# Feed-forward weight combinations: the third sum moved from Vector to GpSimd inside the loop, with separate semaphores for the third and fourth sums

A Trainium2 kernel in raw Bass, reviewed for correctness before it was run.

## The reference

~~~python
import math
import jax, jax.numpy as jnp
from jax import lax
import numpy as np
D_MODEL = 1024
BATCH = 1
SEQ = 512
DEPTH = 2
CHUNK = 64
N_MIXERS = 4
Q_BLOCK = 128
EPS = 1e-6
NEG_INF = -1e30
CONV_WIDTH = 3
MLA_HEADS = 16
MLA_Q_LORA = 256
MLA_KV_LORA = 256
MLA_NOPE = 64
MLA_ROPE = 32
MLA_V = 64
ROPE_THETA = 10000.0
GMLP_BLOCK = 128
GMLP_HALF = 2 * D_MODEL
GMLP_GROUPS = 8
GMLP_GC = GMLP_HALF // GMLP_GROUPS
SWA_WINDOW = 128
WIN_CHUNKS = SWA_WINDOW // CHUNK
WIN_KEYS = WIN_CHUNKS * CHUNK
SWA_Q_HEADS = 16
SWA_KV_HEADS = 4
SWA_GROUP = SWA_Q_HEADS // SWA_KV_HEADS
SWA_HD = 64
REL_BUCKETS = 32
REL_MAX_DIST = 128
FFN_HIDDEN = ((8 * D_MODEL + 3 * 256 - 1) // (3 * 256)) * 256
kernel_name = "hybrid_chunk_causal_interleaved_trunk"
def n_layers_of(m):
    return len(range(m, DEPTH, N_MIXERS))
def rms_norm(x, g):
    xf = x.astype(jnp.float32)
    y = xf * lax.rsqrt(jnp.mean(xf * xf, axis=-1, keepdims=True) + EPS)
    return (y * g.astype(jnp.float32)).astype(x.dtype)
def layer_norm(x, g, b):
    xf = x.astype(jnp.float32)
    mu = jnp.mean(xf, axis=-1, keepdims=True)
    xc = xf - mu
    y = xc * lax.rsqrt(jnp.mean(xc * xc, axis=-1, keepdims=True) + EPS)
    return (y * g.astype(jnp.float32) + b.astype(jnp.float32)).astype(x.dtype)
def rope_tables(seq, dim):
    inv = ROPE_THETA ** (-jnp.arange(0, dim, 2, dtype=jnp.float32) / dim)
    ang = jnp.arange(seq, dtype=jnp.float32)[:, None] * inv[None, :]
    return jnp.cos(ang), jnp.sin(ang)
def apply_rope(x, cos, sin):
    x1, x2 = jnp.split(x.astype(jnp.float32), 2, axis=-1)
    return jnp.concatenate([x1 * cos - x2 * sin, x2 * cos + x1 * sin], axis=-1).astype(x.dtype)
def t5_bucket(rel):
    half = REL_BUCKETS // 2
    max_exact = half // 2
    ret = jnp.where(rel > 0, half, 0)
    n = jnp.abs(rel)
    nf = jnp.maximum(n, 1).astype(jnp.float32)
    large = max_exact + (jnp.log(nf / max_exact) / math.log(REL_MAX_DIST / max_exact)
                         * (half - max_exact)).astype(jnp.int32)
    large = jnp.minimum(large, half - 1)
    return ret + jnp.where(n < max_exact, n, large)
def short_conv_mixer(h, w_in, conv_w, w_out):
    b_gate, c_gate, xt = jnp.split(h @ w_in, 3, axis=-1)
    z = c_gate * xt
    conv = lax.conv_general_dilated(
        z, conv_w[:, None, :], window_strides=(1,), padding=[(CONV_WIDTH - 1, 0)],
        dimension_numbers=('NWC', 'WIO', 'NWC'), feature_group_count=D_MODEL)
    return (b_gate * conv) @ w_out
def mla_mixer(h, w_dq, q_g, w_uq, w_dkv, kv_g, w_ukv, w_o):
    bsz, s, _ = h.shape
    cq = rms_norm(h @ w_dq, q_g)
    q = (cq @ w_uq).reshape(bsz, s, MLA_HEADS, MLA_NOPE + MLA_ROPE)
    q_nope, q_rope = q[..., :MLA_NOPE], q[..., MLA_NOPE:]
    ckv = h @ w_dkv
    c_kv = rms_norm(ckv[..., :MLA_KV_LORA], kv_g)
    kv = (c_kv @ w_ukv).reshape(bsz, s, MLA_HEADS, MLA_NOPE + MLA_V)
    k_nope, v = kv[..., :MLA_NOPE], kv[..., MLA_NOPE:]
    cos, sin = rope_tables(s, MLA_ROPE)
    q_rope = apply_rope(q_rope, cos[:, None, :], sin[:, None, :])
    k_rope = apply_rope(ckv[..., MLA_KV_LORA:], cos, sin)
    scale = (MLA_NOPE + MLA_ROPE) ** -0.5
    pos = jnp.arange(s)
    outs = []
    for j in range(s // Q_BLOCK):
        q0, q1 = j * Q_BLOCK, (j + 1) * Q_BLOCK
        kend = q1
        logits = (jnp.einsum('bqhd,bkhd->bhqk', q_nope[:, q0:q1], k_nope[:, :kend])
                  + jnp.einsum('bqhr,bkr->bhqk', q_rope[:, q0:q1], k_rope[:, :kend]))
        logits = logits.astype(jnp.float32) * scale
        mask = (pos[None, :kend] // CHUNK) <= (pos[q0:q1, None] // CHUNK)
        logits = jnp.where(mask[None, None], logits, NEG_INF)
        p = jax.nn.softmax(logits, axis=-1).astype(v.dtype)
        outs.append(jnp.einsum('bhqk,bkhd->bqhd', p, v[:, :kend]))
    o = jnp.concatenate(outs, axis=1).reshape(bsz, s, MLA_HEADS * MLA_V)
    return o @ w_o
def gmlp_mixer(h, w_in, ln_g, ln_b, w_s, b_s, w_out):
    bsz, s, _ = h.shape
    uv = jax.nn.gelu(h @ w_in)
    u, v = uv[..., :GMLP_HALF], uv[..., GMLP_HALF:]
    v = layer_norm(v, ln_g, ln_b)
    v = v.reshape(bsz, s // GMLP_BLOCK, GMLP_BLOCK, GMLP_GROUPS, GMLP_GC)
    t = jnp.arange(GMLP_BLOCK)
    mask = (t[None, :] // CHUNK) <= (t[:, None] // CHUNK)
    ws = jnp.where(mask[None], w_s, jnp.zeros_like(w_s))
    z = jnp.einsum('gts,bnsgc->bntgc', ws, v) + b_s.T[None, None, :, :, None]
    return (u * z.reshape(bsz, s, GMLP_HALF)) @ w_out
def window_keys(t):
    nc = t.shape[1]
    tp = jnp.concatenate([jnp.zeros_like(t[:, :WIN_CHUNKS - 1]), t], axis=1)
    return jnp.concatenate([tp[:, w:w + nc] for w in range(WIN_CHUNKS)], axis=2)
def swa_sink_mixer(h, w_qkv, sinks, w_o, rel_bias):
    bsz, s, _ = h.shape
    nc = s // CHUNK
    qkv = h @ w_qkv
    qw, kvw = SWA_Q_HEADS * SWA_HD, SWA_KV_HEADS * SWA_HD
    q = qkv[..., :qw].reshape(bsz, nc, CHUNK, SWA_KV_HEADS, SWA_GROUP, SWA_HD)
    k = qkv[..., qw:qw + kvw].reshape(bsz, nc, CHUNK, SWA_KV_HEADS, SWA_HD)
    v = qkv[..., qw + kvw:].reshape(bsz, nc, CHUNK, SWA_KV_HEADS, SWA_HD)
    kw, vw = window_keys(k), window_keys(v)
    logits = jnp.einsum('bcqhgd,bckhd->bchgqk', q, kw).astype(jnp.float32) * SWA_HD ** -0.5
    qi = jnp.arange(CHUNK)
    kj = jnp.arange(WIN_KEYS)
    rel = kj[None, :] - (WIN_CHUNKS - 1) * CHUNK - qi[:, None]
    bias = rel_bias[t5_bucket(rel)].astype(jnp.float32)
    bias = bias.transpose(2, 0, 1).reshape(SWA_KV_HEADS, SWA_GROUP, CHUNK, WIN_KEYS)
    logits = logits + bias[None, None]
    key_chunk = jnp.arange(nc)[:, None] - (WIN_CHUNKS - 1) + kj[None, :] // CHUNK
    valid = key_chunk >= 0
    logits = jnp.where(valid[None, :, None, None, None, :], logits, NEG_INF)
    sink = jnp.broadcast_to(
        sinks.astype(jnp.float32).reshape(SWA_KV_HEADS, SWA_GROUP)[None, None, :, :, None, None],
        logits.shape[:-1] + (1,))
    p = jax.nn.softmax(jnp.concatenate([logits, sink], axis=-1), axis=-1)[..., :-1]
    o = jnp.einsum('bchgqk,bckhd->bcqhgd', p.astype(vw.dtype), vw)
    return o.reshape(bsz, s, qw) @ w_o
def swiglu_ffn(h, w_gate, w_up, w_down):
    return (jax.nn.silu(h @ w_gate) * (h @ w_up)) @ w_down
def setup_inputs(seed: int = 0) -> dict:
    key = jax.random.key(seed)
    ks = iter(jax.random.split(key, 40))
    f32 = jnp.float32
    def w(shape, fan_in):
        return jax.random.normal(next(ks), shape, f32) * fan_in ** -0.5
    def gain(shape):
        return 1.0 + 0.05 * jax.random.normal(next(ks), shape, f32)
    na, nb, ncm, nd = (n_layers_of(m) for m in range(N_MIXERS))
    d = D_MODEL
    return {
        "x": jax.random.normal(next(ks), (BATCH, SEQ, d), f32),
        "norm_mix_g": gain((DEPTH, d)),
        "norm_ffn_g": gain((DEPTH, d)),
        "ffn_w_gate": w((DEPTH, d, FFN_HIDDEN), d),
        "ffn_w_up": w((DEPTH, d, FFN_HIDDEN), d),
        "ffn_w_down": w((DEPTH, FFN_HIDDEN, d), FFN_HIDDEN),
        "final_norm_g": gain((d,)),
        "rel_bias": 0.5 * jax.random.normal(next(ks), (REL_BUCKETS, SWA_Q_HEADS), f32),
        "conv_w_in": w((na, d, 3 * d), d),
        "conv_w": w((na, CONV_WIDTH, d), CONV_WIDTH),
        "conv_w_out": w((na, d, d), d),
        "mla_w_dq": w((nb, d, MLA_Q_LORA), d),
        "mla_q_norm_g": gain((nb, MLA_Q_LORA)),
        "mla_w_uq": w((nb, MLA_Q_LORA, MLA_HEADS * (MLA_NOPE + MLA_ROPE)), MLA_Q_LORA),
        "mla_w_dkv": w((nb, d, MLA_KV_LORA + MLA_ROPE), d),
        "mla_kv_norm_g": gain((nb, MLA_KV_LORA)),
        "mla_w_ukv": w((nb, MLA_KV_LORA, MLA_HEADS * (MLA_NOPE + MLA_V)), MLA_KV_LORA),
        "mla_w_o": w((nb, MLA_HEADS * MLA_V, d), MLA_HEADS * MLA_V),
        "gmlp_w_in": w((ncm, d, 2 * GMLP_HALF), d),
        "gmlp_ln_g": gain((ncm, GMLP_HALF)),
        "gmlp_ln_b": 0.02 * jax.random.normal(next(ks), (ncm, GMLP_HALF), f32),
        "gmlp_w_s": w((ncm, GMLP_GROUPS, GMLP_BLOCK, GMLP_BLOCK), GMLP_BLOCK),
        "gmlp_b_s": gain((ncm, GMLP_GROUPS, GMLP_BLOCK)),
        "gmlp_w_out": w((ncm, GMLP_HALF, d), GMLP_HALF),
        "swa_w_qkv": w((nd, d, (SWA_Q_HEADS + 2 * SWA_KV_HEADS) * SWA_HD), d),
        "swa_sinks": jax.random.normal(next(ks), (nd, SWA_Q_HEADS), f32),
        "swa_w_o": w((nd, SWA_Q_HEADS * SWA_HD, d), SWA_Q_HEADS * SWA_HD),
    }
def reference(x, norm_mix_g, norm_ffn_g, ffn_w_gate, ffn_w_up, ffn_w_down, final_norm_g,
              rel_bias, conv_w_in, conv_w, conv_w_out, mla_w_dq, mla_q_norm_g, mla_w_uq,
              mla_w_dkv, mla_kv_norm_g, mla_w_ukv, mla_w_o, gmlp_w_in, gmlp_ln_g, gmlp_ln_b,
              gmlp_w_s, gmlp_b_s, gmlp_w_out, swa_w_qkv, swa_sinks, swa_w_o):
    for i in range(DEPTH):
        m, j = i % N_MIXERS, i // N_MIXERS
        h = rms_norm(x, norm_mix_g[i])
        if m == 0:
            y = short_conv_mixer(h, conv_w_in[j], conv_w[j], conv_w_out[j])
        elif m == 1:
            y = mla_mixer(h, mla_w_dq[j], mla_q_norm_g[j], mla_w_uq[j], mla_w_dkv[j],
                          mla_kv_norm_g[j], mla_w_ukv[j], mla_w_o[j])
        elif m == 2:
            y = gmlp_mixer(h, gmlp_w_in[j], gmlp_ln_g[j], gmlp_ln_b[j], gmlp_w_s[j],
                           gmlp_b_s[j], gmlp_w_out[j])
        else:
            y = swa_sink_mixer(h, swa_w_qkv[j], swa_sinks[j], swa_w_o[j], rel_bias)
        x = x + y
        h = rms_norm(x, norm_ffn_g[i])
        x = x + swiglu_ffn(h, ffn_w_gate[i], ffn_w_up[i], ffn_w_down[i])
    return rms_norm(x, final_norm_g)
_drawn_inputs = setup_inputs
def setup_inputs(seed=0):
    import zlib
    import numpy as np
    out = dict(_drawn_inputs(seed))
    spreads = {}
    factors = {'mla_q_norm_g': 8.0, 'mla_kv_norm_g': 8.0}
    for name, (base, spread) in spreads.items():
        noise = np.random.default_rng([zlib.crc32(name.encode()), seed]).standard_normal(out[name].shape)
        drawn = base * np.exp(spread * noise) if base else spread * noise
        out[name] = __import__('jax').numpy.asarray(drawn.astype(out[name].dtype))
    for name, factor in factors.items():
        out[name] = (out[name] * factor).astype(out[name].dtype)
    return out
~~~

## The kernel before

This version passed the check below.

Parts that the change does not touch are left out, as marked.

~~~python
from contextlib import ExitStack
import concourse.bass as bass
from concourse import mybir
F32 = mybir.dt.float32
F32R = mybir.dt.float32r
ACT = mybir.ActivationFunctionType
ALU = mybir.AluOpType
ds = bass.ds
P = 128
EPS = 1e-6
X_BANK, X_BANKS = 3, 4
STAT_BANK = 7
OPS = 7
X_OF = [0, 1, 2, 3, 5, 4, 6]
def make_plan():
    shape = {
        "conv_in": (3, 8, [0, 1, 2], 3, [0, 1, 2]),
        "conv_out": (4, 2, [0, 1, 2, 3], 4, [0, 1, 2, 3]),
        "latent": (5, 1, [0, 1, 2, 3, 0], 5, [0, 1, 2, 3, 4]),
        "kv_up": (4, 1, [2, 3, 0, 1], 0, []),
        "q_up": (4, 1, [2, 3, 0, 1], 0, []),
        "mla_out": (4, 2, [0, 1, 2, 3], 4, [0, 1, 2, 3]),
# ... lines 23 to 51 left out
def trunk_kernel(nc, w, consts, out):
    x_dram = w["x"].rearrange("b s d -> (b s) d")
    out_dram = out.rearrange("b s d -> (b s) d")
    S, D = x_dram.shape
    F = w["ffn_w_gate"].shape[2]
    DC = D // P
    FC = F // P
    TB = S // P
    HEADS, NOPE, ROPE, VD = 16, 64, 32, 64
    QK = NOPE + ROPE
    HALF = ROPE // 2
    LORA = w["mla_w_dq"].shape[2]
    LC = LORA // P
    SCALE = float(QK) ** -0.5
    PAIRS = HEADS // 2
    GROUP = 4
    GROUPS = HEADS // GROUP
# ... lines 69 to 77 left out
    G_ROWS = at
    L_OFF = [P * j * (j + 1) // 2 for j in range(TB)]
    L_COLS = L_OFF[-1] + TB * P
    PT_OFF = {0: 0, 1: 512, 3: 896, 2: 1024}
    with ExitStack() as ctx:
        cursor = [0]
        ARENA = 207 * 1024
        arena = ctx.enter_context(nc.sbuf_tensor("arena", [P, ARENA // 4], F32))
        base = nc.sbuf_base - ARENA
        def place(name, dims, dt, offset=None):
            size = 4
            for n in dims[1:]:
# ... lines 90 to 115 left out
        _, TMP, TMP_END = place("tmp_region", [P, 3848], F32)
# ... lines 117 to 121 left out
        N = S // 2
# ... lines 123 to 150 left out
        LAT = DC
        FREE_HI, FREE_LO = HID + (LAT + 2 * LC) * S * 4, HL + (LAT + 2 * LC) * S * 4
# ... lines 153 to 174 left out
        KP = FC // 2
        UNITS = [(0, 2), (2, 2), (4, 2), (6, 2), (8, 2), (10, 1)]
        GROUPS_K = [(0, 4), (4, 4), (8, 3)]
        GROUP_UNITS = (2, 4, 6)
# ... lines 179 to 198 left out
        ps = ctx.enter_context(nc.psum_tensor("ps", [P, 8, 512], F32))
        def sem(name):
            return ctx.enter_context(nc.semaphore(name))
# ... lines 202 to 211 left out
        sum_hi_done, sum_lo_done = sem("sum_hi_done"), sem("sum_lo_done")
        stat_done, root_done, inv_done = sem("stat_done"), sem("root_done"), sem("inv_done")
        conv_step, y_new, y_hi, y_lo = sem("conv_step"), sem("y_new"), sem("y_hi"), sem("y_lo")
        inv_spread, inv_picked, gain_row_in = sem("inv_spread"), sem("inv_picked"), sem("gain_row_in")
        chain_in = [sem(f"chain_in{j}") for j in range(3)]
        side_in = [sem(f"side_in{j}") for j in range(3)]
        own_in = [sem(f"own_in{j}") for j in range(3)]
        chain_added = [sem(f"chain_added{j}") for j in range(3)]
        side_added = [sem(f"side_added{j}") for j in range(3)]
        dw_hi, dw_lo, dw_used = sem("dw_hi"), sem("dw_lo"), sem("dw_used")
        dx_sum, dx_hi, dx_lo = sem("dx_sum"), sem("dx_hi"), sem("dx_lo")
        h_turned, h_copied, tile_done = sem("h_turned"), sem("h_copied"), sem("tile_done")
        added, squared, part_done, gained_done = sem("added"), sem("squared"), sem("part_done"), sem("gained_done")
        root_of, inv_of = sem("root_of"), sem("inv_of")
        h_new, back_turned, back_squared = sem("h_new"), sem("back_turned"), sem("back_squared")
        x_back = sem("x_back")
        xg_new, t_new, x_op_split, x_op_done = sem("xg_new"), sem("t_new"), sem("x_op_split"), sem("x_op_done")
        pair_in = [sem("pair_in_gate"), sem("pair_in_up")]
        sum_done, sum_ve, op_hi, op_lo, op_used = sem("sum_done"), sem("sum_ve"), sem("op_hi"), sem("op_lo"), sem("op_used")
        s1_done, s1_read, w_u3_done, c12_done = sem("s1_done"), sem("s1_read"), sem("w_u3_done"), sem("c12_done")
        c11_done, u2_done, u2_full = sem("c11_done"), sem("u2_done"), sem("u2_full")
        set_read, gate_new, act_done, res_new = sem("set_read"), sem("gate_new"), sem("act_done"), sem("res_new")
        rope_step, k_rope_done = sem("rope_step"), sem("k_rope_done")
        lat_sq, lat_added, ms_done, lat_scaled = sem("lat_sq"), sem("lat_added"), sem("ms_done"), sem("lat_scaled")
        log_done, lat_eps_done = sem("log_done"), sem("lat_eps_done")
        lat_hi, lat_lo = sem("lat_hi"), sem("lat_lo")
        k_prod, k_out, v_prod, v_out = sem("k_prod"), sem("k_out"), sem("v_prod"), sem("v_out")
        k_rope_in, q_tables_in = sem("k_rope_in"), sem("q_tables_in")
        q_prod, q_nope, q_rot = sem("q_prod"), sem("q_nope"), sem("q_rot")
        q_rope_in = [sem(f"q_rope_in{pair}") for pair in range(PAIRS)]
        s_prod, s_read, exp_done = sem("s_prod"), sem("s_read"), sem("exp_done")
        rec_done, p_ready, p_turned = sem("rec_done"), sem("p_ready"), sem("p_turned")
        pt_front, pt_back, pv_done = sem("pt_front"), sem("pt_back"), sem("pv_done")
        o_hi, o_lo = sem("o_hi"), sem("o_lo")
        inv_ready = sem("inv_ready")
        stored = sem("stored")
        out_final = [sem("out_final_ve"), sem("out_final_sc")]
# ... lines 249 to 265 left out
        EVERY = (0, 1)
# ... lines 267 to 270 left out
        BACK, BACK_BANK = [4, 5, 6, 7, 0, 1, 2, 3], [2, 3, 4, 5, 6, 7, 2, 3]
        PRODUCTS = [
# ... lines 273 to 280 left out
        LAST_P = OPS - 1
        UNIT_ORDER = list(range(42))
        UNIT_NO = {n: i + 1 for i, n in enumerate(UNIT_ORDER)}
# ... lines 284 to 297 left out
        W_NS, USED_NS, SUM_NS, X_NS = 42, 41, 12, 21
# ... lines 299 to 328 left out
        def down_w_lo(eng, l, n):
            pos, u = divmod(n, 6)
            eng.wait_ge(dw_hi, W_NS * l + UNIT_NO[n])
            nc.vector.tensor_tensor(w_slot(n, 1), w_buffer(PRODUCTS[pos][1], u), w_slot(n, 0).bitcast(F32),
                                    ALU.subtract).then_inc(dw_lo, 1)
        def down_x_sum(eng, l, pos, g):
            if PRODUCTS[pos][0] != "sum":
                return
            if pos == 1:
                eng.wait_ge(op_used, 2 * OPS * PAIRS_F * (l + 1))
                eng.wait_ge(h_new, PAIRS_F * l + sum(GROUPS_K[g]))
                a, b, op = hid_block("A21", g), hid_block("A22", g), ALU.subtract
# ... lines 341 to 346 left out
        def down_x_hi(eng, l, pos, g):
            if pos == 0:
                eng.wait_ge(h_new, PAIRS_F * l + sum(GROUPS_K[g]))
                if g == 2:
                    eng.wait_ge(op_used, 2 * OPS * PAIRS_F * (l + 1))
            elif PRODUCTS[pos][0] == "sum":
                eng.wait_ge(dx_sum, SUM_NS * l + 3 * (pos - 1) + g + 1)
# ... lines 354 to 356 left out
        def down_x_lo(eng, l, pos, g):
            eng.wait_ge(dx_hi, X_NS * l + 3 * pos + g + 1)
            nc.vector.tensor_tensor(x_slot(g)[:, 1], x_source(pos, g), x_slot(g)[:, 0].bitcast(F32),
                                    ALU.subtract).then_inc(dx_lo, 1)
        def source(name, i, u):
            if name == "conv_in":
# ... lines 363 to 428 left out
        def prepare(eng, make, name, i, u):
# ... lines 430 to 435 left out
            make(eng, name, i + ahead // ub, ahead % ub)
        def product(acc, wh, wl, xh, xl, first, last):
            nc.tensor.matmul(acc, wh, xh, start=first, stop=False)
            nc.tensor.matmul(acc, wh, xl, start=False, stop=False)
            return nc.tensor.matmul(acc, wl, xh, start=False, stop=last)
        def tile_wait(eng, name, i, t):
# ... lines 442 to 446 left out
            else:
                wait(eng, tile_free, i * tb + (plan["prev_tile"][T0[name] + tb + t] - tb + 1))
        def chunk_products(name, i, u, ks, ready, ready0, bank=None):
            pe = nc.tensor
            v, s, _, _ = unit_numbers(name, i, u)
# ... lines 452 to 469 left out
        early, late, every = list(range(DC - 1)), [DC - 1], list(range(DC))
        def first_two(name, ready, ready0, norm=None):
            chunk_products(name, 0, 0, early, ready, ready0)
            at = 4 if norm == 2 else 2
# ... lines 474 to 479 left out
        X_POOL = DC - 3
        def squares_before(n):
            return (0, X_POOL, X_POOL + DC, X_POOL + 2 * DC, X_POOL + 3 * DC)[n]
        ROOT = {0: 0, 1: 1, 2: 2, 3: 5, 4: 6}
        SQ_NEW = [X_POOL, X_POOL + DC - 1]
# ... lines 485 to 503 left out
        Q_BANK = [6, 7, 3, 6, 7, 3, 6, 7, 6, 7, 6, 7]
# ... lines 505 to 508 left out
        PAIRS_F = FC // 2
        def group_no(l, i, par):
            return i * 2 + (2 * PAIRS_F * l + par)
        def op_no(l, i, par, p):
            return i * (2 * OPS) + (2 * OPS * PAIRS_F * l + OPS * par + p)
        def after(l, i, par):
            if par == 0:
                return l, i, 1
            return l, i + 1, 0
        def blocks(par):
            even, odd = pair_raw[:, par, 0:DC:2, :], pair_raw[:, par, 1:DC:2, :]
            return {"A11": even[:, :, P:2 * P], "A12": odd[:, :, P:2 * P],
                    "A21": even[:, :, 0:P], "A22": odd[:, :, 0:P]}
        def wide(part, n):
            return part[:, n, :].rearrange("p (c m) -> p c m", m=P)
        def part_of(par, part):
            b = blocks(par)
            if part == 0:
                return slice(0, 1), b["A11"].unsqueeze(1)
            if part == 1:
                return slice(1, 4), w_sum[:, 0:3, :].rearrange("p n (c m) -> p n c m", m=P)
            if part == 2:
                return slice(5, 6), w_sum[:, 3:4, :].rearrange("p n (c m) -> p n c m", m=P)
            return slice(4, 7, 2), pair_raw[:, par, 1:DC:2, :].rearrange("p c (n m) -> p n c m", m=P)[:, ::-1]
        PART_SIZE, PART_DONE, USED_BEFORE = [1, 3, 1, 2], [1, 4, 5, 7], [1, 4, 6, 7]
        READY = [1, 4, 4, 4, 7, 5, 7]
        def four(part):
            return part.rearrange("p n (c m) -> p n c m", m=P)
        def make_op_hi(eng, l, i, par, part):
            if part in (0, 3):
                wait(eng, pair_in[par], i * 16 + 16 * (PAIRS_F * l + 1))
            else:
                wait(eng, sum_done, i * 4 + (4 * PAIRS_F * l + 2 * par + 2))
                wait(eng, sum_ve, i * 4 + (4 * PAIRS_F * l + 2 * par + part))
            slots, src = part_of(par, part)
            nc.scalar.activation(four(op_w_hi[:, slots, :]), src, ACT.Copy).then_inc(op_hi, PART_SIZE[part])
        def make_op_lo(eng, l, i, par, part):
            wait(eng, op_hi, op_no(l, i, par, 0) + PART_DONE[part])
            slots, src = part_of(par, part)
            nc.vector.tensor_tensor(four(op_w_lo[:, slots, :]), src, four(op_w_hi[:, slots, :]).bitcast(F32),
                                    ALU.subtract).then_inc(op_lo, PART_SIZE[part])
        block = ctx.enter_context(nc.Block())
        @block.sync
        def _(sp):
            def load_x(c):
                n = D // 4
                sp.dma_start(x_nat[:, :, c * n:(c + 1) * n],
                             x_dram.rearrange("(t p) d -> p t d", p=P)[:, :, c * n:(c + 1) * n]).then_inc(x_in[c], 16)
            sp.dma_start(ident, consts[:, 0:P]).then_inc(ident_in, 16)
            load_x(0)
            load_unit(sp, "conv_in", 0, 0)
            load_x(1)
# ... lines 561 to 563 left out
            def load_group(l, i, par):
                if isinstance(i, int):
                    sp.wait_ge(w_lo, U0[("conv_out", "mla_out")[l]] + 6 + 2 * par)
                else:
                    wait_apart(sp, op_lo, op_no(l, i, par, 0) - OPS)
                m = (gates, ups)[par][l]
                sp.dma_start(pair_raw[:, par, :, :], m[:, :, ds(i * (2 * P), 2 * P)]).then_inc(pair_in[par], 16)
            def load_down(l):
                for u in range(6):
                    if u % 2 == 0:
                        sp.wait_ge(op_lo, op_no(l, PAIRS_F - 1, 1, 0) + (0, OPS, OPS)[u // 2])
                    sp.dma_start(w_buffer("chain", u), down_rows(l, u, 0, 0)).then_inc(chain_in[u // 2], 16)
                sp.wait_ge(op_used, 2 * OPS * PAIRS_F * (l + 1))
                for u in range(6):
                    if u % 2 == 0:
# ... lines 579 to 624 left out
            sp.wait_ge(stored, 16 * TB)
        def latents(pool):
            pool.wait_ge(tile_done, 2)
            pool.dma_start(mask[:, :], consts[:, P:P + S]).then_inc(tables_in, 16)
            for n, table in enumerate((k_own, k_other)):
                pool.dma_start(table[:, :], consts[:, P + (n + 3) * S:P + (n + 4) * S]).then_inc(tables_in, 16)
            for n, table in enumerate((q_cos, q_sin)):
                pool.dma_start(table[:, :], consts[:, P + (n + 1) * S:P + (n + 2) * S]).then_inc(q_tables_in, 16)
        @block.gpsimd
        def _(pool):
            nc.gpsimd.memset(mean[:, :], 1.0 / D).then_inc(mean_set, 1)
            nc.gpsimd.memset(small[:, :], EPS).then_inc(mean_set, 1)
            nc.gpsimd.memset(z[:, 0:2], 0.0).then_inc(z_pad, 1)
            def load_gains(row, g):
                n = g.shape[0]
                pool.dma_start(gain_rows[row:row + n, :], g).then_inc(gain_in, 16)
            load_gains(rows["ffn0"], w["norm_ffn_g"].rearrange("l (r c) -> (l r) c", c=P))
            load_gains(rows["final"], w["final_norm_g"].rearrange("(r c) -> r c", c=P))
# ... lines 643 to 645 left out
            def add_square(m):
                pool.wait_ge(x_copied, m + 1)
                wait(pool, sq_added, m)
                nc.gpsimd.tensor_tensor(sq[:, :], xT[:, m, :], xT[:, m, :], ALU.mult).then_inc(sq_new, 1)
                pool.wait_ge(sq_new, m + 1)
                pool.wait_ge(sq_zero, 1)
                nc.gpsimd.tensor_tensor(sq_sum[:, :], sq_sum[:, :], sq[:, :], ALU.add).then_inc(sq_added, 1)
            def weight_sums(l, i, par):
                b = blocks(par)
                done = i * 4 + (4 * PAIRS_F * l + 2 * par)
                free = op_no(l, i, par, 0) - OPS
                wait(pool, pair_in[par], i * 16 + 16 * (PAIRS_F * l + 1))
                if not isinstance(free, int) or free >= 0:
                    wait(pool, op_lo, free + 4)
                    wait(pool, sum_done, done)
                nc.gpsimd.tensor_tensor(wide(w_sum, 0), b["A21"], b["A22"], ALU.add).then_inc(sum_done, 1)
                if not isinstance(free, int) or free >= 0:
                    wait(pool, op_lo, free + 4)
                    wait(pool, sum_ve, done)
                wait(pool, sum_done, done + 1)
                nc.gpsimd.tensor_tensor(wide(w_sum, 1), wide(w_sum, 0), b["A11"], ALU.subtract).then_inc(sum_done, 1)
            def ffn(l):
                with pool.Fori(1, PAIRS_F) as i:
                    for par in range(2):
                        weight_sums(l, i, par)
            nc.gpsimd.memset(sq_sum[:, :], 0.0).then_inc(sq_zero, 1)
            for m in range(X_POOL):
                add_square(m)
            def normalise(hd):
                par = hd % 2
                for n, js in enumerate(((3, 1), (2, 0))):
                    pool.wait_ge(rec_done, 2 * hd + n + 1)
                    for j in js:
                        blk = prob[:, par, L_OFF[j]:L_OFF[j] + (j + 1) * P]
                        ins = nc.gpsimd.tensor_scalar(blk, blk, rec[:, par, j:j + 1], 1.0, ALU.mult, ALU.mult)
                ins.then_inc(p_ready, 1)
            def o_weights_lo(u):
                v, s, _, _ = unit_numbers("mla_out", 0, u)
                pool.wait_ge(w_hi, v + 1)
                if u == 0:
                    pool.wait_ge(w_lo, v)
                nc.gpsimd.tensor_tensor(wgt_lo[:, s, :], raw[:, s, :], wgt_hi[:, s, :].bitcast(F32),
                                        ALU.subtract).then_inc(w_lo, 1)
            def down_sums(l):
                for pos, buffer, odd, half in ((1, "chain", 0, 1), (2, "chain", 1, 1), (4, "side", 0, 1), (6, "chain", 1, 0)):
# ... lines 691 to 693 left out
                    for u in range(6):
                        pool.wait_ge(dw_lo, W_NS * l + UNIT_NO[6 * (2 if pos == 6 else pos - 1) + u])
                        pool.dma_start(w_buffer(buffer, u), down_rows(l, u, odd, half), accum_op=ALU.add
                                       ).then_inc({"chain": chain_added, "side": side_added}[buffer][u // 2], 16)
# ... lines 698 to 709 left out
        def _(sc):
# ... lines 711 to 764 left out
            conv_body(DC - 1)
            def x_op_hi_of(l, c, step, first, last):
                sc.wait_ge(t_new, DC * 2 * l + 4 * c + (1, 3, 4)[step])
                nc.scalar.activation(x_op_hi[:, c, first:last, :], stage[:, first + 1:last + 1, :],
# ... lines 769 to 796 left out
            def ffn(l, n_root):
                def copy_u2(g, op0, bank):
                    wait(sc, op_used, op0 + 3)
                    wait(sc, w_u3_done, g)
                    nc.scalar.activation(u2, ps[:, bank, 0:N], ACT.Copy).then_inc(u2_done, 1)
                def group(i, par, first=False):
                    g, op0 = group_no(l, i, par), op_no(l, i, par, 0)
                    nxt = after(l, i, par)
                    wait(sc, op_used, op0 + 1)
                    wait(sc, s1_read, g)
                    if first and par:
# ... lines 808 to 814 left out
                    for part in range(1, 4):
                        wait(sc, op_used, op0 + USED_BEFORE[part])
                        make_op_hi(sc, *nxt, part)
                        if par and part == 1:
                            wait(sc, gate_new, i + (PAIRS_F * l + 1))
                            nc.scalar.activation(gate, gate, ACT.Silu).then_inc(act_done, 1)
                def down_group():
                    i = PAIRS_F - 1
                    g, op0 = group_no(l, i, 1), op_no(l, i, 1, 0)
                    sc.wait_ge(op_used, op0 + 1)
                    sc.wait_ge(s1_read, g)
                    nc.scalar.activation(s1[:, :], ps[:, 4, 0:N], ACT.Copy).then_inc(s1_done, 1)
                    sc.wait_ge(op_used, op0 + 2)
                    down_w_hi(sc, l, 0)
                    down_x_hi(sc, l, 0, 0)
# ... lines 830 to 832 left out
                    down_x_hi(sc, l, 0, 1)
                    sc.wait_ge(op_used, op0 + 4)
                    down_w_hi(sc, l, 1)
                    sc.wait_ge(op_used, op0 + 6)
                    down_w_hi(sc, l, 2)
                    sc.wait_ge(op_used, op0 + OPS)
                    sc.wait_ge(c11_done, g + 1)
                    down_w_hi(sc, l, 3)
# ... lines 841 to 1031 left out
        def _(ve):
# ... lines 1033 to 1037 left out
            for m in range(DC):
                ve.wait_ge(x_hi, m + 1)
                nc.vector.scalar_tensor_tensor(xg_lo[:, m, :], ps[:, X_BANK + m % X_BANKS, :],
                                               gain[:, rows["mix0"] + m:rows["mix0"] + m + 1],
                                               xg_hi[:, m, :].bitcast(F32), ALU.mult, ALU.subtract).then_inc(x_lo, 1)
                if m in (0, 3):
                    u = m // 3
                    ve.wait_ge(front_hi, u + 1)
                    nc.vector.tensor_tensor(wgt_lo[:, u, 0:512], raw[:, u, 0:512], wgt_hi[:, u, 0:512].bitcast(F32),
                                            ALU.subtract).then_inc(front_lo, 1)
                    ve.wait_ge(w_hi, u + 1)
                    nc.vector.tensor_tensor(wgt_lo[:, u, 512:1024], raw[:, u, 512:1024],
                                            wgt_hi[:, u, 512:1024].bitcast(F32), ALU.subtract).then_inc(w_lo, 1)
                elif m == 6:
                    unit_lo(ve, *plan["home"][2])
# ... lines 1053 to 1064 left out
            ve.wait_ge(sq_rest, 3)
            nc.vector.tensor_tensor(sum_lo[:, :], c_r[:, :], sum_hi[:, :].bitcast(F32), ALU.subtract).then_inc(sum_lo_done, 1)
            ve.wait_ge(z_pad, 1)
            ve.wait_ge(gain_ready, 2)
            ve.wait_ge(inv_ready, 1)
            ve.wait_ge(sum_lo_done, 1)
            def conv_body(i, first=False, bank=0):
# ... lines 1072 to 1096 left out
                nc.vector.tensor_tensor(chunk(hid_lo, i), y[:, :], chunk(hid_hi, i).bitcast(F32),
                                        ALU.subtract).then_inc(y_lo, 1)
                if not first:
                    prepare(ve, unit_lo, "conv_in", i, 2)
            conv_body(0, first=True)
            conv_body(1, bank=X_BANK)
            with ve.Fori(2, DC - 1) as i:
                conv_body(i)
            conv_body(DC - 1)
            def first_sums(l):
                b = blocks(1)
                done = 4 * PAIRS_F * l + 2
                ve.wait_ge(pair_in[1], 16 * (PAIRS_F * l + 1))
                ve.wait_ge(op_lo, op_no(l, 0, 1, 0) - OPS + 4)
                ve.wait_ge(sum_done, done)
                nc.vector.tensor_tensor(wide(w_sum, 0), b["A21"], b["A22"], ALU.add).then_inc(sum_done, 1)
                third_sum(l, 0, 1)
                ve.wait_ge(sum_done, done + 1)
                nc.vector.tensor_tensor(wide(w_sum, 1), wide(w_sum, 0), b["A11"], ALU.subtract).then_inc(sum_done, 1)
            def third_sum(l, i, par):
                b = blocks(par)
                wait(ve, pair_in[par], i * 16 + 16 * (PAIRS_F * l + 1))
                wait(ve, op_lo, op_no(l, i, par, 0) - OPS + 4)
                nc.vector.tensor_tensor(wide(w_sum, 2), b["A11"], b["A21"], ALU.subtract).then_inc(sum_ve, 1)
            def fourth_sum(l, i, par):
                wait(ve, sum_done, i * 4 + (4 * PAIRS_F * l + 2 * par + 2))
                wait(ve, op_lo, op_no(l, i, par, 0) - OPS + 5)
                nc.vector.tensor_tensor(wide(w_sum, 3), blocks(par)["A12"], wide(w_sum, 1), ALU.subtract).then_inc(sum_ve, 1)
            def residual(m, bank, used):
                wait(ve, w_used, used)
                nc.vector.tensor_tensor(chunk(xT, m), ps[:, bank, :], chunk(xT, m), ALU.add).then_inc(tile_free, 1)
            def x_op_lo_of(l, c, step, first, last):
                ve.wait_ge(x_op_split, 12 * l + 3 * c + step + 1)
                nc.vector.tensor_tensor(x_op_lo[:, c, first:last, :], stage[:, first + 1:last + 1, :],
                                        x_op_hi[:, c, first:last, :].bitcast(F32), ALU.subtract).then_inc(x_op_done, 1)
            def out_body(name, i):
                l = int(name == "mla_out")
                for u in range(4):
                    m = 4 * i + u
                    c = m // 2
                    t0 = DC * 2 * l + 4 * c
                    def weights(m):
                        if 0 <= m < 4:
                            unit_lo(ve, name, 1, m)
                        elif m >= 4:
                            make_op_lo(ve, l, 0, 0, m - 4)
# ... lines 1143 to 1151 left out
                    if m % 2 == 0:
                        nc.vector.tensor_tensor(stage[:, 2, :], stage[:, 0, :], stage[:, 1, :],
                                                ALU.subtract).then_inc(t_new, 1)
                        if m == 4:
                            third_sum(l, 0, 0)
# ... lines 1157 to 1159 left out
                    else:
                        ve.wait_ge(t_new, t0 + 1)
                        nc.vector.tensor_tensor(stage[:, 3, :], stage[:, 5, :], stage[:, 2, :],
                                                ALU.subtract).then_inc(t_new, 1)
                        nc.vector.tensor_tensor(stage[:, 4, :], stage[:, 5, :], stage[:, 0, :],
                                                ALU.subtract).then_inc(t_new, 1)
                        ve.wait_ge(t_new, t0 + 2)
                        nc.vector.tensor_tensor(stage[:, 7, :], stage[:, 6, :], stage[:, 3, :],
                                                ALU.subtract).then_inc(t_new, 1)
                        x_op_lo_of(l, c, 1, 2, 4)
                        add_square()
                        x_op_lo_of(l, c, 2, 4, 7)
                        if m == DC - 1:
                            weights(m)
            out_body("conv_out", 0)
            out_body("conv_out", 1)
            def ffn(l, n_inv):
                def group(i, par, first=False, last=False):
                    g, op0 = group_no(l, i, par), op_no(l, i, par, 0)
                    nxt = None if last and par else after(l, i, par)
                    then = None if last else after(*nxt)
                    b0 = 4 * par
                    pair = hid[:, ds(i * 2, 2), :].rearrange("p a (h n) -> p (a h) n", h=2)
                    to = pair if par else gate
                    def weights(part):
                        if nxt is not None:
                            make_op_lo(ve, *nxt, part)
                        else:
                            down_w_lo(ve, l, part)
                    early = first and par == 0
                    if early:
                        first_sums(l)
                    weights(0)
                    if nxt is not None:
                        fourth_sum(*nxt)
                    else:
                        down_x_lo(ve, l, 0, 0)
                    wait(ve, op_used, op0 + 5)
                    wait(ve, s1_done, g + 1)
                    if not par:
# ... lines 1200 to 1213 left out
                        wait(ve, u2_full, g - 2 * l)
                    nc.vector.tensor_tensor(w_u3[:, :, :], ps[:, b0 + 2, :].rearrange("p (h n) -> p h n", h=2),
                                            u2.unsqueeze(1).broadcast_to([P, 2, N]), ALU.add).then_inc(w_u3_done, 1)
                    if nxt is None:
                        down_x_lo(ve, l, 0, 1)
                    else:
                        weights(2)
                    wait(ve, op_used, op0 + 7)
                    wait(ve, w_u3_done, g + 1)
                    if early:
                        ve.wait_ge(s1_read, g + 1)
                    wait(ve, c11_done, g + 1)
                    nc.vector.tensor_tensor(to[:, 2, :], ps[:, b0 + 3, N:S], w_u3[:, 0, :], ALU.add).then_inc(c12_done, 1)
                    nc.vector.tensor_tensor(to[:, 0:2, :], ps[:, b0 + 2:b0 + 4, 0:N],
                                            w_u3[:, 1, :].unsqueeze(1).broadcast_to([P, 2, N]),
                                            ALU.add).then_inc(set_read, 1)
                    if nxt is not None:
                        weights(3)
                    if then is not None:
                        third_sum(*then)
                    if first and par == 0:
                        ve.wait_ge(inv_ready, n_inv + 1)
                    wait(ve, c12_done, g + 1)
                    wait(ve, set_read, g + 1)
                    if par:
                        wait(ve, act_done, i + (PAIRS_F * l + 1))
                        nc.vector.tensor_tensor(pair, pair, gate, ALU.mult).then_inc(h_new, 1)
                    else:
                        wide_gate = gate.rearrange("p (a h) n -> p a (h n)", a=2)
                        nc.vector.tensor_tensor(wide_gate, wide_gate, inv[:, :].unsqueeze(1).broadcast_to([P, 2, S]),
                                                ALU.mult).then_inc(gate_new, 1)
                for par in range(2):
                    group(0, par, first=True)
                with ve.Fori(1, PAIRS_F - 1) as i:
                    for par in range(2):
                        group(i, par)
                for par in range(2):
                    group(PAIRS_F - 1, par, last=True)
# ... lines 1252 to 1272 left out
            def down(l):
# ... lines 1274 to 1281 left out
                ve.wait_ge(inv_picked, 2 * l + 1)
                nc.vector.tensor_scalar(minus_inv, inv_col, -1.0, None, ALU.mult).then_inc(inv_picked, 1)
                for n in UNIT_ORDER[4:]:
                    pos, r = divmod(n, 6)
# ... lines 1286 to 1308 left out
            def back_lo(i):
                m = BACK[i]
                ve.wait_ge(x_hi, DC + i + 1)
                nc.vector.scalar_tensor_tensor(xg_lo[:, m, :], xT[:, m, :],
                                               gain[:, rows["mix1"] + m:rows["mix1"] + m + 1],
                                               xm_hi[:, m, :].bitcast(F32), ALU.mult, ALU.subtract).then_inc(x_lo, 1)
            ffn(0, 1)
            down(0)
# ... lines 1317 to 1354 left out
            def latent_lo(k, g):
                c_ = (c_kv, c_q)[k]
                for c in range(LC):
                    n = LC * k + c
                    ve.wait_ge(lat_hi, n + 1)
                    nc.vector.scalar_tensor_tensor(hid_lo[:, LAT + n, :], c_[:, c, :],
                                                   gain[:, rows[g] + c:rows[g] + c + 1],
                                                   hid_hi[:, LAT + n, :].bitcast(F32), ALU.mult,
                                                   ALU.subtract).then_inc(lat_lo, 1)
            unit_lo(ve, "latent", 0, 3)
            ve.wait_ge(sq_added, squares_before(3))
            ve.wait_ge(sum_hi_done, 2)
            nc.vector.tensor_tensor(sum_lo[:, :], sq_sum[:, :], sum_hi[:, :].bitcast(F32), ALU.subtract).then_inc(sum_lo_done, 1)
            ve.wait_ge(stat_done, 3)
            nc.vector.tensor_scalar(lat_eps[:, :], ps[:, STAT_BANK, :], EPS, EPS, ALU.add, ALU.mult).then_inc(lat_eps_done, 1)
# ... lines 1370 to 1403 left out
            nc.vector.tensor_tensor(lat_sum_lo[:, :], lat_square[:, 0, :], lat_sum_hi[:, :].bitcast(F32),
                                    ALU.subtract).then_inc(sum_lo_done, 1)
            prepare(ve, unit_lo, "latent", 0, LC + 2)
            latent_mean(1)
# ... lines 1408 to 1430 left out
            def row_low(hd, ns=(0, 1, 2, 3)):
# ... lines 1432 to 1434 left out
                for n in ns:
                    j = (3, 1, 2, 0)[n]
                    W = (j + 1) * P
# ... lines 1438 to 1461 left out
            def head_out(pair):
                ve.wait_ge(o_hi, pair + 1)
                nc.vector.tensor_tensor(hid_lo[:, pair, :], ps[:, 6 + pair % 2, :], hid_hi[:, pair, :].bitcast(F32),
                                        ALU.subtract).then_inc(o_lo, 1)
            rotate(0)
            rotate(1)
# ... lines 1468 to 1520 left out
        def _(pe):
# ... lines 1522 to 1543 left out
            keep_warm(3)
            def wide_phase(name, ready, ready0, norm=None):
                first_two(name, ready, ready0, norm)
                for u in range(2, shape[name][0]):
# ... lines 1548 to 1609 left out
            wide_phase("conv_out", y_lo, 0)
            def seven_product(l, i, par, p, ks, first=False, last=False):
                bank, half = ((0, 0), (2, 0), (1, 1) if first else (0, 0), (2, 1), (1, 0), (3, 1), (3, 0))[p]
                g = group_no(l, i, par)
                if ks[0] == 0:
                    wait(pe, op_lo, op_no(l, i, par, 0) + READY[p])
                    if p == 0:
                        wait(pe, set_read, g - 1)
# ... lines 1618 to 1621 left out
                if p == 4 and not first:
# ... lines 1623 to 1626 left out
                    for k in ks:
                        ins = nc.tensor.matmul(acc, op_w_lo[:, p, k * P:(k + 1) * P], x_op_hi[:, k, x, :],
                                               start=False, stop=k == DC // 2 - 1)
                    ins.then_inc(op_used, 1)
                    return
                if p == 2 and last:
                    for k in ks:
# ... lines 1634 to 1636 left out
                        ins = nc.tensor.matmul(acc, op_w_lo[:, p, k * P:(k + 1) * P], x_op_hi[:, k, x, :], start=False,
                                               stop=k == DC // 2 - 1, skip_group_check=True)
                    ins.then_inc(op_used, 1)
                    return
                if p == 2 and not first:
# ... lines 1642 to 1645 left out
                    for k in ks:
                        ins = nc.tensor.matmul(acc, op_w_lo[:, p, k * P:(k + 1) * P], x_op_hi[:, k, x, :], start=False,
                                               stop=k == DC // 2 - 1, skip_group_check=True)
                    ins.then_inc(op_used, 1)
                    return
                for k in ks:
# ... lines 1652 to 1656 left out
                if ks[-1] == DC // 2 - 1:
                    ins.then_inc(op_used, 1)
            def seven_phase(l, norm):
                tile0 = T0[("conv_out", "mla_out")[l]] + 4
# ... lines 1661 to 1828 left out
            def logits(hd):
# ... lines 1830 to 1832 left out
                for n, js in enumerate(((3,), (1,), (2, 0))):
                    if hd:
                        pe.wait_ge(s_read, 3 * (hd - 1) + n + 1)
                    for j in js:
                        W = (j + 1) * P
# ... lines 1838 to 1956 left out
_INS = ["x", "norm_mix_g", "norm_ffn_g", "ffn_w_gate", "ffn_w_up", "ffn_w_down", "final_norm_g", "conv_w_in",
# ... lines 1958 to 1973 left out
def kernel(**inputs):
# ... lines 1975 to 1979 left out
    for name in _INS:
        a = np.ascontiguousarray(inputs[name])
        arrays[f"in_{name}"] = a
        args[name] = nc.dram_tensor(f"in_{name}", a.shape, mybir.dt.from_np(a.dtype), kind="ExternalInput").ap()
# ... lines 1984 to 1986 left out
    consts = nc.dram_tensor("constants", table.shape, F32, kind="ExternalInput").ap()
    out = nc.dram_tensor("out", shape, F32, kind="ExternalOutput").ap()
# ... lines 1989 to 1992 left out
~~~

## The change

Each feed-forward group needs four linear combinations of its weight blocks before the seven products can be split into high and low parts. The change takes the third combination, A11 minus A21, off the busy Vector queue for every group inside GpSimd's loop, and issues it on GpSimd right after the two sums already made there. Vector keeps the third sum only for the two groups at the start of each layer. Since two engines now make third sums, the joint counter `sum_ve` is split into `sum_third` and `sum_fourth`, each counting one per group.

~~~diff
--- before.py
+++ after.py
@@ -226,9 +226,10 @@
         h_new, back_turned, back_squared = sem("h_new"), sem("back_turned"), sem("back_squared")
         x_back = sem("x_back")
         xg_new, t_new, x_op_split, x_op_done = sem("xg_new"), sem("t_new"), sem("x_op_split"), sem("x_op_done")
         pair_in = [sem("pair_in_gate"), sem("pair_in_up")]
-        sum_done, sum_ve, op_hi, op_lo, op_used = sem("sum_done"), sem("sum_ve"), sem("op_hi"), sem("op_lo"), sem("op_used")
+        sum_done, sum_third, sum_fourth = sem("sum_done"), sem("sum_third"), sem("sum_fourth")
+        op_hi, op_lo, op_used = sem("op_hi"), sem("op_lo"), sem("op_used")
         s1_done, s1_read, w_u3_done, c12_done = sem("s1_done"), sem("s1_read"), sem("w_u3_done"), sem("c12_done")
         c11_done, u2_done, u2_full = sem("c11_done"), sem("u2_done"), sem("u2_full")
         set_read, gate_new, act_done, res_new = sem("set_read"), sem("gate_new"), sem("act_done"), sem("res_new")
         rope_step, k_rope_done = sem("rope_step"), sem("k_rope_done")
@@ -538,9 +539,9 @@
             if part in (0, 3):
                 wait(eng, pair_in[par], i * 16 + 16 * (PAIRS_F * l + 1))
             else:
                 wait(eng, sum_done, i * 4 + (4 * PAIRS_F * l + 2 * par + 2))
-                wait(eng, sum_ve, i * 4 + (4 * PAIRS_F * l + 2 * par + part))
+                wait(eng, sum_third if part == 1 else sum_fourth, group_no(l, i, par) + 1)
             slots, src = part_of(par, part)
             nc.scalar.activation(four(op_w_hi[:, slots, :]), src, ACT.Copy).then_inc(op_hi, PART_SIZE[part])
         def make_op_lo(eng, l, i, par, part):
             wait(eng, op_hi, op_no(l, i, par, 0) + PART_DONE[part])
@@ -660,11 +661,13 @@
                     wait(pool, sum_done, done)
                 nc.gpsimd.tensor_tensor(wide(w_sum, 0), b["A21"], b["A22"], ALU.add).then_inc(sum_done, 1)
                 if not isinstance(free, int) or free >= 0:
                     wait(pool, op_lo, free + 4)
-                    wait(pool, sum_ve, done)
+                    wait(pool, sum_fourth, group_no(l, i, par))
                 wait(pool, sum_done, done + 1)
                 nc.gpsimd.tensor_tensor(wide(w_sum, 1), wide(w_sum, 0), b["A11"], ALU.subtract).then_inc(sum_done, 1)
+                if not isinstance(i, int):
+                    nc.gpsimd.tensor_tensor(wide(w_sum, 2), b["A11"], b["A21"], ALU.subtract).then_inc(sum_third, 1)
             def ffn(l):
                 with pool.Fori(1, PAIRS_F) as i:
                     for par in range(2):
                         weight_sums(l, i, par)
@@ -1116,13 +1119,15 @@
             def third_sum(l, i, par):
                 b = blocks(par)
                 wait(ve, pair_in[par], i * 16 + 16 * (PAIRS_F * l + 1))
                 wait(ve, op_lo, op_no(l, i, par, 0) - OPS + 4)
-                nc.vector.tensor_tensor(wide(w_sum, 2), b["A11"], b["A21"], ALU.subtract).then_inc(sum_ve, 1)
+                if l or par:
+                    wait(ve, sum_third, group_no(l, i, par))
+                nc.vector.tensor_tensor(wide(w_sum, 2), b["A11"], b["A21"], ALU.subtract).then_inc(sum_third, 1)
             def fourth_sum(l, i, par):
                 wait(ve, sum_done, i * 4 + (4 * PAIRS_F * l + 2 * par + 2))
                 wait(ve, op_lo, op_no(l, i, par, 0) - OPS + 5)
-                nc.vector.tensor_tensor(wide(w_sum, 3), blocks(par)["A12"], wide(w_sum, 1), ALU.subtract).then_inc(sum_ve, 1)
+                nc.vector.tensor_tensor(wide(w_sum, 3), blocks(par)["A12"], wide(w_sum, 1), ALU.subtract).then_inc(sum_fourth, 1)
             def residual(m, bank, used):
                 wait(ve, w_used, used)
                 nc.vector.tensor_tensor(chunk(xT, m), ps[:, bank, :], chunk(xT, m), ALU.add).then_inc(tile_free, 1)
             def x_op_lo_of(l, c, step, first, last):
@@ -1176,9 +1181,8 @@
             def ffn(l, n_inv):
                 def group(i, par, first=False, last=False):
                     g, op0 = group_no(l, i, par), op_no(l, i, par, 0)
                     nxt = None if last and par else after(l, i, par)
-                    then = None if last else after(*nxt)
                     b0 = 4 * par
                     pair = hid[:, ds(i * 2, 2), :].rearrange("p a (h n) -> p (a h) n", h=2)
                     to = pair if par else gate
                     def weights(part):
@@ -1228,10 +1232,8 @@
                                             w_u3[:, 1, :].unsqueeze(1).broadcast_to([P, 2, N]),
                                             ALU.add).then_inc(set_read, 1)
                     if nxt is not None:
                         weights(3)
-                    if then is not None:
-                        third_sum(*then)
                     if first and par == 0:
                         ve.wait_ge(inv_ready, n_inv + 1)
                     wait(ve, c12_done, g + 1)
                     wait(ve, set_read, g + 1)
~~~

## The check

The check is the build for the chip, then a run in the instruction-level simulator with its race detector on. The run must end, and the outputs must be finite and agree with the reference within bounds. The ways it can end:

A. it passes
B. a data race: two accesses to the same memory (SBUF, PSUM or DRAM) that nothing orders, a PSUM bank conflict among them
C. a semaphore race: a wait that different increments can meet, or an increment or clear that is not ordered with a wait and can change what the wait sees
D. deadlock or hang: instructions wait on each other for ever, whether the build finds the cycle, the simulator stops, or the run times out
E. NaN or inf turns up in an output or on the way
F. wrong values: finite, but they differ from the reference by more than the check allows
G. a read of memory that was never written or still holds another tile's data, or an access out of bounds
H. the build refuses the kernel: no space, an operand or instruction that the hardware rules do not allow, or a check of the builder such as low-precision accumulation
I. the chip stops the program with an error

## The review, before the run

Numbers used: `FFN_HIDDEN` is 2816, so FC = 22, PAIRS_F = 11 and there are 22 groups per layer. The group number is g = 22l + 2i + par, and `op_no(l, i, par, 0)` equals 7g.

**Increment counts, `sum_third`.** Vector makes (l,0,0) in `out_body` at m == 4 and (l,0,1) in `first_sums`. GpSimd makes i = 1..10 for both parities, because `pool.Fori(1, PAIRS_F)` gives a register and the guard is `not isinstance(i, int)`. That is 2 + 20 = 22 per layer. The removed `third_sum(*then)` covered exactly (l,1,0) to (l,10,1), so no group is missed or made twice. ScalarE's wait for g + 1 on part 1 matches.

**Increment counts, `sum_fourth`.** `fourth_sum(*nxt)` runs in every group except the last, giving (l,0,1) to (l,10,1), or 21. The one for (l,0,0) must sit in the elided part of `out_body`. The old waits on `sum_ve` (2g + 1, 2g + 2) already required it, so there are 22 per layer. GpSimd's wait for g replaces a wait for 2g on the joint counter and still proves that the fourth sum of group g-1 has read slot 1.

**Two engines on one semaphore.** This place deserves the least trust.
- Vector to GpSimd: before its first third sum, (l,1,0), GpSimd waits `op_lo` for `free + 4`, the low half of part 1 of (l,0,1). That needs `op_hi`, for which ScalarE waited on `sum_third` at 22l + 2. Vector's two increments therefore come first.
- GpSimd to Vector: `if l or par: wait(ve, sum_third, group_no(l, i, par))` makes (1,0,0) wait for all 22 increments of layer 0.
- Within the loop, group g+1's increment follows low part 1 of g. That in turn follows ScalarE's wait for g + 1, so no wait can be met by a later group's increment.

**`w_sum` slot 2.** Its readers are part 1 high on ScalarE and part 1 low on Vector. GpSimd overwrites it after `wait(pool, op_lo, free + 4)`, which orders both reads of group g-1. Vector's low read has no direct wait on GpSimd, but `sum_third` → ScalarE → `op_hi` → Vector carries the order.

**`pair_raw`.** GpSimd has waited on `pair_in[par]` at the top of `weight_sums`. The reload of that parity waits for `op_lo` at 7(g-1), so all of group g-2 is finished, its third sum included. Vector's direct `pair_in` wait inside the loop is gone. `fourth_sum` still follows `sum_done`, which GpSimd raises after that wait, and the low parts follow `op_hi`. The reuse by `load_down` rests on the same `op_lo` chain.

**GpSimd back to back.** The Trainium skill's GPSIMD Engine Reference says consecutive Pool instructions are no barrier between its cores. The third sum reads only raw weights and writes slot 2, so it depends on neither preceding sum. The existing wait between sums one and two stays.

**Deadlock.** For group g GpSimd needs low part 1 of g-1 and the fourth sum of g-1, both made by Vector in group g-2. It also needs the weight load, which waits only on groups up to g-2. ScalarE needs the third sum of g during group g-1, so there is no cycle. Vector's own waits in `third_sum` are met by work already done.

**Build and numerics.** GpSimd already takes these strided fp32 block views, and the operands stay in SBUF. The subtraction and its operand order are unchanged. One net semaphore is added; the visible declarations come to about 115. Loop waits use the same kind of affine expression as before. The small build risk is an elided line that still names `sum_ve` or `then`; every visible use was changed.

Chances: A 89, B 3, C 3, D 2, E 0.3, F 0.7, G 0.5, H 1.4, I 0.1.

Forecast: A

## The result

The version passed the check.

## An earlier try

An earlier version of this change failed with a data race:

~~~text
RaceCondition: Single-core race (core 0)
WRITE(w_sum_77) without proper synchronization with prior op WRITE(w_sum_77) which is Pool instruction #27, but this WRITE is only synchronized with Pool instructions through #24.
Prior Instruction I-450 :  PL TensorTensor out=[dt.float32@w_sum_77_set+1024:[[2048, 128], [1, 512]]] in=[dt.float32@pair_raw_74_set+128:[[4096, 128], [512, 4], [1, 128]], dt.float32@pair_raw_74_set:[[4096, 128], [512, 4], [1, 128]]] op=AluOpType.subtract  update:S[sum_third]++1
Current Instruction I-2421 : DVE TensorTensor wait:S[pair_in_gate]>=16 out=[dt.float32@w_sum_77_set+1024:[[2048, 128], [1, 512]]] in=[dt.float32@pair_raw_74_set+128:[[4096, 128], [512, 4], [1, 128]], dt.float32@pair_raw_74_set:[[4096, 128], [512, 4], [1, 128]]] op=AluOpType.subtract  update:S[sum_third]++1
~~~

From that version to this one:

~~~diff
--- before.py
+++ after.py
@@ -659,19 +659,20 @@
                 if not isinstance(free, int) or free >= 0:
                     wait(pool, op_lo, free + 4)
                     wait(pool, sum_done, done)
                 nc.gpsimd.tensor_tensor(wide(w_sum, 0), b["A21"], b["A22"], ALU.add).then_inc(sum_done, 1)
                 if not isinstance(free, int) or free >= 0:
                     wait(pool, op_lo, free + 4)
                     wait(pool, sum_fourth, group_no(l, i, par))
                 wait(pool, sum_done, done + 1)
                 nc.gpsimd.tensor_tensor(wide(w_sum, 1), wide(w_sum, 0), b["A11"], ALU.subtract).then_inc(sum_done, 1)
-                nc.gpsimd.tensor_tensor(wide(w_sum, 2), b["A11"], b["A21"], ALU.subtract).then_inc(sum_third, 1)
+                if not isinstance(i, int):
+                    nc.gpsimd.tensor_tensor(wide(w_sum, 2), b["A11"], b["A21"], ALU.subtract).then_inc(sum_third, 1)
             def ffn(l):
                 with pool.Fori(1, PAIRS_F) as i:
                     for par in range(2):
                         weight_sums(l, i, par)
             nc.gpsimd.memset(sq_sum[:, :], 0.0).then_inc(sq_zero, 1)
             for m in range(X_POOL):
                 add_square(m)
             def normalise(hd):
                 par = hd % 2
@@ -1113,18 +1114,20 @@
                 ve.wait_ge(sum_done, done)
                 nc.vector.tensor_tensor(wide(w_sum, 0), b["A21"], b["A22"], ALU.add).then_inc(sum_done, 1)
                 third_sum(l, 0, 1)
                 ve.wait_ge(sum_done, done + 1)
                 nc.vector.tensor_tensor(wide(w_sum, 1), wide(w_sum, 0), b["A11"], ALU.subtract).then_inc(sum_done, 1)
             def third_sum(l, i, par):
                 b = blocks(par)
                 wait(ve, pair_in[par], i * 16 + 16 * (PAIRS_F * l + 1))
                 wait(ve, op_lo, op_no(l, i, par, 0) - OPS + 4)
+                if l or par:
+                    wait(ve, sum_third, group_no(l, i, par))
                 nc.vector.tensor_tensor(wide(w_sum, 2), b["A11"], b["A21"], ALU.subtract).then_inc(sum_third, 1)
             def fourth_sum(l, i, par):
                 wait(ve, sum_done, i * 4 + (4 * PAIRS_F * l + 2 * par + 2))
                 wait(ve, op_lo, op_no(l, i, par, 0) - OPS + 5)
                 nc.vector.tensor_tensor(wide(w_sum, 3), blocks(par)["A12"], wide(w_sum, 1), ALU.subtract).then_inc(sum_fourth, 1)
             def residual(m, bank, used):
                 wait(ve, w_used, used)
                 nc.vector.tensor_tensor(chunk(xT, m), ps[:, bank, :], chunk(xT, m), ALU.add).then_inc(tile_free, 1)
             def x_op_lo_of(l, c, step, first, last):
~~~

## Why

The earlier try and the final version differ in two edits, and the race report shows what one of them prevents.

**One writer per third sum.** In the report both instructions write `w_sum_77_set+1024`. A slot is 512 elements, so this is slot 2. Both read `pair_raw_74_set+128` and `pair_raw_74_set`, which are `A11` and `A21` of parity 0. The Vector one carries `wait:S[pair_in_gate]>=16`. In `third_sum` that is 16 · (11l + i + 1) with l = 0 and i = 0, so it is the third sum of group 0.

The Pool instruction reads the same parity-0 blocks, which the loop's own instruction would do too. But the loop shown, `pool.Fori(1, PAIRS_F)`, starts at i = 1, and its first third sum waits for `op_lo` at 11, the low half of part 1 of group 1, which Vector makes after its third sum of group 0. The loop's write therefore cannot be the prior one, and `weight_sums` must also be reached with a plain integer i, from a call among the lines left out. Its own tests `isinstance(free, int)` point the same way.

In the earlier try the third sum in `weight_sums` was unconditional. Pool made it for that integer call too, and Vector made it again in `out_body` at m == 4. The values are equal, but nothing ordered the two writes: Vector was synchronised with Pool through #24 and the write was #27. The guard `if not isinstance(i, int):` removes the copy on Pool.

The counts agree with this. Vector makes the third sums of (l,0,0) and (l,0,1), and Pool those of i = 1..10 in both parities, 22 per layer. ScalarE's part 1 waits for `group_no(l, i, par) + 1`. With an extra increment per integer call, that wait could have been met before the third sum of its own group. The tool stopped at the memory race, so this second effect was not run by itself.

**Slot 2 reused by another engine.** Pool waits `op_lo` for `free + 4`, which is 7(g-1) + 4. Parts 0 and 1 have sizes 1 and 3, so the low half of part 1 of group g-1 has finished reading slots 0 to 2. It waited on `op_hi`, so ScalarE's read is finished as well. A target of `free + 1` could leave the slot still being read; not run.

**One counter, two incrementers.** Pool's first third sum, (l,1,0), follows the low half of part 1 of (l,0,1). ScalarE had waited for `sum_third` at 22l + 2 before the high half, so both Vector increments come first. In the other direction, `if l or par: wait(ve, sum_third, group_no(l, i, par))` makes Vector's (1,0,0) wait for all 22 increments of layer 0. The `op_lo` wait already on that path also lies behind them, through `op_hi`. Whether the new wait is needed is not settled, since both edits came together and neither was run alone.

**Slot 1 and the split counter.** `wait(pool, sum_fourth, group_no(l, i, par))` shows that the fourth sum of group g-1 has read slot 1 before Pool overwrites it. This needs one fourth sum per group. The one for (l,0,0) stands in lines left out, and the passing run is consistent with it being there.

**`pair_raw` reload.** For a register i, `load_group` waits for `op_lo` at 7(g-1), which covers groups up to g-2. The third sum of g-2 lies behind that through `sum_third`, ScalarE and `op_hi`, so the moved third sum is no late reader at this reload.

## On a chip

The pass does not show whether the move saves time on a chip. The Trainium skill's SBUF page says that a Vector instruction with two SBUF inputs and a GpSimd instruction that reads SBUF exclude each other on the shared port, so the moved sum may hold up Vector's low-half subtractions; nothing shown measures it.

## The review in hindsight

The forecast was right. The deciding step was the count per engine: "Vector makes (l,0,0) in `out_body` at m == 4 and (l,0,1) in `first_sums`" with GpSimd at i = 1..10 through the guard `not isinstance(i, int)`, 22 in all. The earlier failure is a breach of that partition, and the review named the guard that keeps it. It also named the semaphore shared by two engines as the place of least trust and ordered the increments both ways.

One gap is real. The review used the guard to count the loop's trips but did not ask why it is needed when the loop shown only ever passes a register. The printed tests `not isinstance(free, int) or free >= 0` in `weight_sums` suggest an integer call, and that call is where the earlier try raced. The conclusion is unaffected, because the guard covers it.

## What to carry to other kernels

When work moves from one engine to another inside a helper, list every call of that helper, those outside the loop included, and check that each group's value is still made exactly once. A second copy of the same value is still a race when nothing orders the two writes: the earlier try wrote equal data to the same slot from two engines and was refused. When two engines then increment one semaphore, count the increments per engine and find the wait that orders the hand-over in each direction.
